# Start-up of the input projection: the first weight block is loaded and split in halves, and the opening order of four engines is rearranged around it

A Trainium2 kernel in raw Bass, reviewed for correctness before it was run.

## The reference

~~~python
import jax
import jax.numpy as jnp
from jax import lax
import numpy as np
D_MODEL = 1024
BATCH = 1
SEQ = 512
DEPTH = 1
ATT_HEADS = 8
ATT_KV_HEADS = 2
ATT_HEAD_DIM = 64
ATT_GROUP = ATT_HEADS // ATT_KV_HEADS
ATT_WIDTH = ATT_HEADS * ATT_HEAD_DIM
ATT_KV_WIDTH = ATT_KV_HEADS * ATT_HEAD_DIM
WINDOW = 128
ATT_BLOCK = 128
DN_HEADS = 4
DN_HEAD_DIM = 128
DN_WIDTH = DN_HEADS * DN_HEAD_DIM
CONV_WIDTH = 4
DN_CHUNK = 64
D_MIX = ATT_WIDTH + DN_WIDTH
IN_SPLITS = (ATT_WIDTH, ATT_KV_WIDTH, ATT_KV_WIDTH, 3 * DN_WIDTH, DN_HEADS, DN_HEADS, DN_WIDTH)
D_IN_PROJ = ATT_WIDTH + 2 * ATT_KV_WIDTH + 4 * DN_WIDTH + 2 * DN_HEADS
PEER_HEADS = 8
N_KEYS = 128
N_EXPERTS = N_KEYS * N_KEYS
PEER_QDIM = 128
PEER_HALF = PEER_QDIM // 2
PEER_TOPK = 16
PEER_TOKEN_BLOCK = 128
EPS = 1e-6
kernel_name = "hybrid_swa_sink_gdn_peer_block"
def rms_norm(x, g):
    xf = x.astype(jnp.float32)
    y = xf * lax.rsqrt(jnp.mean(xf * xf, axis=-1, keepdims=True) + EPS)
    return (y * g.astype(jnp.float32)).astype(x.dtype)
def l2norm(x):
    return x * lax.rsqrt(jnp.sum(x * x, axis=-1, keepdims=True) + EPS)
def sliding_window_sink_attention(q, k, v, sinks):
    B, S = q.shape[0], q.shape[1]
    nb = S // ATT_BLOCK
    f32 = jnp.float32
    qb = q.reshape(B, nb, ATT_BLOCK, ATT_KV_HEADS, ATT_GROUP, ATT_HEAD_DIM).astype(f32)
    def band(t):
        tb = t.reshape(B, nb, ATT_BLOCK, ATT_KV_HEADS, ATT_HEAD_DIM).astype(f32)
        prev = jnp.pad(tb[:, :-1], ((0, 0), (1, 0), (0, 0), (0, 0), (0, 0)))
        return jnp.concatenate([prev, tb], axis=2)
    kb, vb = band(k), band(v)
    s = jnp.einsum('bnqhgd,bnkhd->bnhgqk', qb, kb) * (ATT_HEAD_DIM ** -0.5)
    qi = jnp.arange(ATT_BLOCK)[:, None]
    kj = jnp.arange(2 * ATT_BLOCK)[None, :]
    rel = qi + ATT_BLOCK - kj
    in_window = (rel >= 0) & (rel < WINDOW)
    key_exists = (jnp.arange(nb)[:, None, None] > 0) | (kj[None] >= ATT_BLOCK)
    mask = in_window[None] & key_exists
    s = jnp.where(mask[None, :, None, None], s, -jnp.inf)
    sink = sinks.astype(f32).reshape(ATT_KV_HEADS, ATT_GROUP)[None, None, :, :, None, None]
    m = jnp.maximum(jnp.max(s, axis=-1, keepdims=True), sink)
    p = jnp.exp(s - m)
    denom = jnp.sum(p, axis=-1, keepdims=True) + jnp.exp(sink - m)
    o = jnp.einsum('bnhgqk,bnkhd->bnqhgd', p / denom, vb)
    return o.reshape(B, S, ATT_WIDTH)
def causal_conv_silu(x, w):
    S = x.shape[1]
    xp = jnp.pad(x, ((0, 0), (CONV_WIDTH - 1, 0), (0, 0)))
    y = sum(xp[:, j:j + S] * w[j] for j in range(CONV_WIDTH))
    return jax.nn.silu(y)
def gated_delta_rule(q, k, v, g, beta):
    B, S, H, D = q.shape
    C = DN_CHUNK
    nc = S // C
    f32 = jnp.float32
    def chunks(t):
        return t.reshape(B, nc, C, H, D).transpose(0, 3, 1, 2, 4)
    q, k, v = chunks(q), chunks(k), chunks(v)
    g = g.reshape(B, nc, C, H).transpose(0, 3, 1, 2)
    beta = beta.reshape(B, nc, C, H).transpose(0, 3, 1, 2)
    gc = jnp.cumsum(g, axis=-1)
    causal = jnp.tril(jnp.ones((C, C), dtype=bool))
    strict = jnp.tril(jnp.ones((C, C), dtype=bool), k=-1)
    diff = gc[..., :, None] - gc[..., None, :]
    decay_mat = jnp.where(causal, jnp.exp(jnp.where(causal, diff, 0.0)), 0.0)
    kb = k * beta[..., None]
    m_low = jnp.where(strict, jnp.einsum('bhncd,bhnjd->bhncj', kb, k) * decay_mat, 0.0)
    a_mat = m_low + jnp.eye(C, dtype=f32)
    rhs = jnp.concatenate([v * beta[..., None], kb * jnp.exp(gc)[..., None]], axis=-1)
    sol = lax.linalg.triangular_solve(a_mat, rhs, left_side=True, lower=True, unit_diagonal=True)
    u, w = sol[..., :D], sol[..., D:]
    qk = jnp.where(causal, jnp.einsum('bhncd,bhnjd->bhncj', q, k) * decay_mat, 0.0)
    q_dec = q * jnp.exp(gc)[..., None]
    k_dec = k * jnp.exp(gc[..., -1:] - gc)[..., None]
    chunk_decay = jnp.exp(gc[..., -1])
    def step(state, inp):
        u_c, w_c, qk_c, qd_c, kd_c, cd_c = inp
        v_new = u_c - jnp.einsum('bhcd,bhde->bhce', w_c, state)
        o_c = jnp.einsum('bhcd,bhde->bhce', qd_c, state) + jnp.einsum('bhcj,bhje->bhce', qk_c, v_new)
        state = state * cd_c[..., None, None] + jnp.einsum('bhcd,bhce->bhde', kd_c, v_new)
        return state, o_c
    xs = tuple(jnp.moveaxis(t, 2, 0) for t in (u, w, qk, q_dec, k_dec, chunk_decay))
    init = jnp.zeros((B, H, D, D), dtype=f32)
    _, o = lax.scan(step, init, xs)
    return o.transpose(1, 0, 3, 2, 4).reshape(B, S, H, D)
def peer(xn, w_q, sub_keys, u_tab, v_tab):
    B, S, D = xn.shape
    T = B * S
    xt = xn.reshape(T, D)
    q = (xt @ w_q).reshape(T, PEER_HEADS, 2, PEER_HALF)
    s = jnp.einsum('thpc,hpnc->thpn', q, sub_keys)
    s_top, i_top = lax.top_k(s, PEER_TOPK)
    cand_s = (s_top[:, :, 0, :, None] + s_top[:, :, 1, None, :]).reshape(T, PEER_HEADS, PEER_TOPK * PEER_TOPK)
    cand_i = (i_top[:, :, 0, :, None] * N_KEYS + i_top[:, :, 1, None, :]).reshape(T, PEER_HEADS, PEER_TOPK * PEER_TOPK)
    best_s, pos = lax.top_k(cand_s, PEER_TOPK)
    idx = jnp.take_along_axis(cand_i, pos, axis=-1)
    gate = jax.nn.softmax(best_s.astype(jnp.float32), axis=-1).astype(xn.dtype)
    nblk = T // PEER_TOKEN_BLOCK
    hk = PEER_HEADS * PEER_TOPK
    def block(args):
        xb, ib, gb = args
        act = jax.nn.gelu(jnp.einsum('tkd,td->tk', u_tab[ib], xb), approximate=False)
        return jnp.einsum('tk,tkd->td', act * gb, v_tab[ib])
    out = lax.map(block, (xt.reshape(nblk, PEER_TOKEN_BLOCK, D),
                          idx.reshape(nblk, PEER_TOKEN_BLOCK, hk),
                          gate.reshape(nblk, PEER_TOKEN_BLOCK, hk)))
    return out.reshape(B, S, D)
def hybrid_layer(h, norm_mix_g, w_in, att_q_norm_g, att_k_norm_g, att_sinks, att_out_norm_g,
                 dn_conv_w, dn_a_log, dn_dt_bias, dn_out_norm_g, w_out, norm_ffn_g,
                 peer_w_q, peer_sub_keys, peer_u, peer_v):
    B, S, _ = h.shape
    f32 = jnp.float32
    xn = rms_norm(h, norm_mix_g)
    proj = xn @ w_in
    offs = []
    acc = 0
    for width in IN_SPLITS[:-1]:
        acc += width
        offs.append(acc)
    q_a, k_a, v_a, qkv_d, a_d, b_d, z_d = jnp.split(proj, offs, axis=-1)
    q_a = rms_norm(q_a.reshape(B, S, ATT_HEADS, ATT_HEAD_DIM), att_q_norm_g)
    k_a = rms_norm(k_a.reshape(B, S, ATT_KV_HEADS, ATT_HEAD_DIM), att_k_norm_g)
    v_a = v_a.reshape(B, S, ATT_KV_HEADS, ATT_HEAD_DIM)
    att = sliding_window_sink_attention(q_a, k_a, v_a, att_sinks).astype(h.dtype)
    att = rms_norm(att, att_out_norm_g)
    qkv = causal_conv_silu(qkv_d.astype(f32), dn_conv_w.astype(f32))
    q_d, k_d, v_d = jnp.split(qkv, 3, axis=-1)
    shp = (B, S, DN_HEADS, DN_HEAD_DIM)
    q_d = l2norm(q_d.reshape(shp)) * (DN_HEAD_DIM ** -0.5)
    k_d = l2norm(k_d.reshape(shp))
    v_d = v_d.reshape(shp)
    g = -jnp.exp(dn_a_log.astype(f32)) * jax.nn.softplus(a_d.astype(f32) + dn_dt_bias.astype(f32))
    beta = jax.nn.sigmoid(b_d.astype(f32))
    o = gated_delta_rule(q_d, k_d, v_d, g, beta)
    o = rms_norm(o, dn_out_norm_g) * jax.nn.silu(z_d.astype(f32).reshape(shp))
    dn = o.reshape(B, S, DN_WIDTH).astype(h.dtype)
    h = h + jnp.concatenate([att, dn], axis=-1) @ w_out
    h = h + peer(rms_norm(h, norm_ffn_g), peer_w_q, peer_sub_keys, peer_u, peer_v)
    return h
def setup_inputs(seed: int = 0) -> dict:
    key = jax.random.key(seed)
    ks = jax.random.split(key, 20)
    L = DEPTH
    nrm = jax.random.normal
    dt = jnp.exp(jax.random.uniform(ks[9], (L, DN_HEADS), minval=jnp.log(1e-3), maxval=jnp.log(1e-1)))
    return {
        "x": nrm(ks[0], (BATCH, SEQ, D_MODEL), jnp.float32),
        "norm_mix_g": 1.0 + 0.02 * nrm(ks[1], (L, D_MODEL), jnp.float32),
        "w_in": nrm(ks[2], (L, D_MODEL, D_IN_PROJ), jnp.float32) * D_MODEL ** -0.5,
        "att_q_norm_g": 1.0 + 0.02 * nrm(ks[3], (L, ATT_HEAD_DIM), jnp.float32),
        "att_k_norm_g": 1.0 + 0.02 * nrm(ks[4], (L, ATT_HEAD_DIM), jnp.float32),
        "att_sinks": nrm(ks[5], (L, ATT_HEADS), jnp.float32),
        "att_out_norm_g": 1.0 + 0.02 * nrm(ks[6], (L, ATT_WIDTH), jnp.float32),
        "dn_conv_w": nrm(ks[7], (L, CONV_WIDTH, 3 * DN_WIDTH), jnp.float32) * CONV_WIDTH ** -0.5,
        "dn_a_log": jnp.log(jax.random.uniform(ks[8], (L, DN_HEADS), minval=1.0, maxval=16.0)),
        "dn_dt_bias": dt + jnp.log(-jnp.expm1(-dt)),
        "dn_out_norm_g": 1.0 + 0.02 * nrm(ks[10], (L, DN_HEAD_DIM), jnp.float32),
        "w_out": nrm(ks[11], (L, D_MIX, D_MODEL), jnp.float32) * D_MIX ** -0.5,
        "norm_ffn_g": 1.0 + 0.02 * nrm(ks[12], (L, D_MODEL), jnp.float32),
        "peer_w_q": nrm(ks[13], (L, D_MODEL, PEER_HEADS * PEER_QDIM), jnp.float32) * D_MODEL ** -0.5,
        "peer_sub_keys": nrm(ks[14], (L, PEER_HEADS, 2, N_KEYS, PEER_HALF), jnp.float32) * PEER_HALF ** -0.5,
        "peer_u": nrm(ks[15], (L, N_EXPERTS, D_MODEL), jnp.float32) * D_MODEL ** -0.5,
        "peer_v": nrm(ks[16], (L, N_EXPERTS, D_MODEL), jnp.float32) * D_MODEL ** -0.5,
    }
def reference(x, norm_mix_g, w_in, att_q_norm_g, att_k_norm_g, att_sinks, att_out_norm_g,
              dn_conv_w, dn_a_log, dn_dt_bias, dn_out_norm_g, w_out, norm_ffn_g,
              peer_w_q, peer_sub_keys, peer_u, peer_v):
    h = x
    for l in range(DEPTH):
        h = hybrid_layer(h, norm_mix_g[l], w_in[l], att_q_norm_g[l], att_k_norm_g[l], att_sinks[l],
                         att_out_norm_g[l], dn_conv_w[l], dn_a_log[l], dn_dt_bias[l], dn_out_norm_g[l],
                         w_out[l], norm_ffn_g[l], peer_w_q[l], peer_sub_keys[l], peer_u[l], peer_v[l])
    return h
_drawn_inputs = setup_inputs
def setup_inputs(seed=0):
    import zlib
    import numpy as np
    out = dict(_drawn_inputs(seed))
    spreads = {}
    factors = {'att_q_norm_g': 4.441,
     'att_k_norm_g': 5.587,
     'att_sinks': 3.416,
     'att_out_norm_g': 4.938,
     'dn_out_norm_g': 7.314,
     'norm_ffn_g': 8.0,
     'peer_w_q': 4.865,
     'peer_sub_keys': 4.872,
     'peer_u': 5.362,
     'peer_v': 4.868}
    for name, (base, spread) in spreads.items():
        noise = np.random.default_rng([zlib.crc32(name.encode()), seed]).standard_normal(out[name].shape)
        drawn = base * np.exp(spread * noise) if base else spread * noise
        out[name] = jnp.asarray(drawn.astype(out[name].dtype))
    for name, factor in factors.items():
        out[name] = (out[name] * factor).astype(out[name].dtype)
    return out
~~~

## The kernel before

This version passed the check below.

Parts that the change does not touch are left out, as marked.

~~~python
from contextlib import ExitStack
import concourse.bass as bass
from concourse import mybir
P = 128
T = 512
TB = T // P
D = 1024
KD = D // P
EPS = 1e-6
HD = 64
NH = 8
NKV = 2
GRP = NH // NKV
ATT = NH * HD
KVW = NKV * HD
DH = 128
DN = 4
DNW = DN * DH
TAPS = 4
CH = 64
CT = 3 * DN
W_TOK = ATT + 2 * KVW
# ... lines 23 to 25 left out
W_END = W_Z0 + DNW
PH = 8
NK = 128
HALF = 64
TOPK = 16
HA = PH * TOPK
PAIRS = [(0, 1, 16), (1, 1, 8), (2, 1, 5), (3, 1, 4), (4, 1, 3), (5, 3, 2), (8, 8, 1)]
NPAIR = sum(r * w for _, r, w in PAIRS)
GT = 4
NG = NK // GT
EARLY = 80
NU = 4
TD = T - P
GRP4 = 2
AHEAD = 5
GJ = 2 * GT
BIG = 3.0e38
# ... lines 43 to 45 left out
ALU = mybir.AluOpType
ACT = mybir.ActivationFunctionType
AX = mybir.AxisListType.X
# ... lines 49 to 78 left out
class Memory:
    def __init__(self, nc):
        self.nc, self.live = nc, {}
    def take(self, name, shape, dt=F32, at_end=False):
        size = 4
        for n in shape[1:]:
# ... lines 85 to 150 left out
def input_projection(nc, m, ps, sem, x, norm_mix_g, w_in, conv_w, a_log, dt_bias, q_norm_g, k_norm_g):
    NCONV = 6
# ... lines 153 to 155 left out
    NC_ = len(cols)
    AB, KV, Z1 = NCONV + 3, NCONV + 2, NCONV + 4
    order = [AB, 0, 1, 2, 3, NCONV, NCONV + 1, KV, 4, 5, Z1]
    def at(n, lag):
        return order[n - lag] if 0 <= n - lag < NC_ and order[n - lag] < NCONV else None
    made, ident_ready = sem("masks_made"), 2
    x_in = [sem(f"x_in{b}") for b in range(TB)]
    g_in = sem("mix_gain_in")
    w_ld = [sem("w_in0"), sem("w_in1")]
    small_in = sem("small_in")
    squares, scale, normed, x_hi = sem("x_squares"), sem("x_scale"), sem("x_normed"), sem("x_in_hi")
    w_hi, w_lo, pads = sem("w_in_hi"), sem("w_in_lo"), sem("conv_pads")
    convd, silud, done = sem("conv_done"), sem("silu_done"), sem("proj_done")
    squared, scaled, unit = sem("qk_squared"), sem("qk_scaled"), sem("qk_unit")
    att_sq, att_pow, att_unit = sem("att_squares"), sem("att_pow"), sem("att_unit")
    z1, z2, z3, b2 = sem("gate_z"), sem("gate_softplus"), sem("gate_alog"), sem("gate_beta")
    plink, vlink, alink = sem("proj_pool"), sem("proj_vec"), sem("proj_scal")
    banks = Banks(ps, done, {"act": sem("proj_by_act"), "dve": sem("proj_by_dve")})
    first = [("xT", 0), ("xT", 1), ("tokens", 0), ("xT", 2), ("tokens", 1), ("xT", 3), ("tokens", 2), ("tokens", 3)]
    for what, b in first:
        if what == "xT":
            for half in range(2):
                banks.add(("xT", b, half), "dve")
        else:
            banks.add(("tokens", AB, b), "act")
    for n, c in enumerate(order):
        if c < NCONV:
            for i in range(2):
                banks.add(("conv", c, i), "act")
        elif c != AB:
            for b in range(TB):
                banks.add(("tokens", c, b), "act")
        if at(n, 2) is not None:
            for i in range(2):
# ... lines 190 to 202 left out
    with ExitStack() as ctx:
# ... lines 204 to 219 left out
        ssa = sb("att_ss", [P, TB, NH + NKV])
        qg = sb("att_qg", [P, HD])
        kg = sb("att_kg", [P, HD])
        alog = sb("alog", [P, DN])
        dtb = sb("dtb", [P, DN])
        zz = sb("gate_zz", [P, TB, DN])
        za = sb("gate_za", [P, TB, DN])
        eb = sb("gate_eb", [P, TB, DN])
        kn = sb("att_kn", [P, TB, KVW])
        qn = xn[:].rearrange("p i d -> p (i d)").rearrange("p (b d) -> p b d", b=TB)
        with nc.Block() as block:
            @block.sync
            def _(sp):
                def load_w(n):
                    if n >= 2:
                        sp.wait_ge(w_lo, n - 1)
                    c0, w = cols[order[n]]
                    sp.dma_start(wraw[:, n % 2, :, 0:w], wview[:, :, c0:c0 + w]).then_inc(w_ld[n % 2], 16)
                xv = x[0].rearrange("(b p) d -> b p d", p=P)
                for b in range(TB):
                    sp.dma_start(xs[:, b, :], xv[b]).then_inc(x_in[b], 16)
                    if b == 0:
                        sp.dma_start(gain[:], norm_mix_g[0:1, :].broadcast_to([P, D])).then_inc(g_in, 16)
                    if b == 1:
                        load_w(0)
                load_w(1)
                sp.dma_start(wconv[:].rearrange("p j c -> p (j c)"), conv_w).then_inc(small_in, 16)
                sp.dma_start(alog[:], a_log[0:1, :].broadcast_to([P, DN])).then_inc(small_in, 16)
                sp.dma_start(dtb[:], dt_bias[0:1, :].broadcast_to([P, DN])).then_inc(small_in, 16)
                sp.dma_start(qg[:], q_norm_g[0:1, :].broadcast_to([P, HD])).then_inc(small_in, 16)
                sp.dma_start(kg[:], k_norm_g[0:1, :].broadcast_to([P, HD])).then_inc(small_in, 16)
                for n in range(2, NC_):
                    load_w(n)
            @block.gpsimd
            def _(pool):
                mask_link = build_masks(nc, m, pool, made)
                nc.gpsimd.memset(convin[:, :, :, 0:TAPS - 1], 0.0).then_inc(pads, 1)
                pool.wait_ge(pads, 1)
                link = chain(pool, plink, [0])
                for b in range(TB):
# ... lines 260 to 264 left out
                fill_masks(nc, m, mask_link)
                pool.wait_ge(squared, 2 * DN)
                link(nc.gpsimd.tensor_scalar(ssd[:], ssd[:], EPS, None, ALU.add))
                link(nc.gpsimd.tensor_tensor(ssd[:], ssd[:], m.neg_half[:, 0:1].unsqueeze(2)
                                             .broadcast_to([P, 2 * DN, TB]), ALU.pow))
                nc.gpsimd.tensor_scalar(ssd[:, 0:DN, :], ssd[:, 0:DN, :], DH ** -0.5, None,
                                        ALU.mult).then_inc(scaled, 1)
                pool.wait_ge(att_sq, TB)
                link(nc.gpsimd.tensor_scalar(ssa[:], ssa[:], 1.0 / HD, EPS, ALU.mult, ALU.add))
                nc.gpsimd.tensor_tensor(ssa[:], ssa[:], m.neg_half[:, 0:1].unsqueeze(2)
                                        .broadcast_to([P, TB, NH + NKV]), ALU.pow).then_inc(att_pow, 1)
            @block.scalar
            def _(act):
                link = chain(act, alink, [0])
                def split_w(n):
                    act.wait_ge(w_ld[n % 2], 16 * (n // 2 + 1))
                    if n >= 2:
                        banks.wait_full(act, last(n - 2))
                    w = cols[order[n]][1]
                    nc.scalar.activation(wh[:, n % 2, :, 0:w], wraw[:, n % 2, :, 0:w], ACT.Copy).then_inc(w_hi, 1)
                def square(b):
                    act.wait_ge(x_in[b], 16)
                    if b:
                        act.wait_ge(squares, b)
                    nc.scalar.activation(junk[:], xs[:, b, :], ACT.Square,
                                         accum_out=ss[:, b:b + 1]).then_inc(squares, 1)
                def x_high(b):
                    for half in range(2):
                        g = ("xT", b, half)
                        banks.wait_full(act, g)
                        nc.scalar.activation(xh[:, 4 * half:4 * half + 4, b * P:(b + 1) * P],
                                             banks.bank(g)[:].rearrange("p (k t) -> p k t", k=4),
                                             ACT.Copy).then_inc(x_hi, 1)
                def tok_out(i):
                    for tile in (2 * i, 2 * i + 1):
                        bank = banks.bank(("tok", tile))
                        banks.wait_full(act, ("tok", tile))
                        if tile < 2 * DN:
                            if tile:
                                act.wait_ge(squared, tile)
                            for b in range(TB):
                                v = slice(b * DH, (b + 1) * DH)
                                t = nc.scalar.activation(sq[:, v], bank[:, v], ACT.Square,
                                                         accum_out=ssd[:, tile, b:b + 1])
                            t.then_inc(squared, 1)
                        nc.scalar.activation(m.tok[:, tile, :], bank[:], ACT.Copy).then_inc(banks.taken["act"], 1)
                square(0)
                square(1)
                x_high(0)
                split_w(0)
                square(2)
                square(3)
                for b in range(1, TB):
                    x_high(b)
                split_w(1)
                for n, c in enumerate(order):
                    if c < NCONV:
                        for i in range(2):
                            g = ("conv", c, i)
                            banks.wait_full(act, g)
                            if c >= 2:
                                act.wait_ge(convd, c - 1)
                            elif i == 0:
                                act.wait_ge(pads, 1)
                            nc.scalar.activation(convin[:, c % 2, i, TAPS - 1:], banks.bank(g)[:],
                                                 ACT.Copy).then_inc(banks.taken["act"], 1)
                    else:
                        for b in range(TB):
                            g = ("tokens", c, b)
# ... lines 334 to 348 left out
                    if n == 1:
                        act.wait_ge(small_in, 5 * 16)
                        nc.scalar.activation(alog[:], alog[:], ACT.Exp).then_inc(z3, 1)
                        banks.wait_taken(act, ("tokens", AB, TB - 1))
                        nc.scalar.activation(eb[:], m.ab[:, :, DN:], ACT.Exp, scale=-1.0).then_inc(b2, 1)
                        act.wait_ge(z1, 1)
# ... lines 355 to 361 left out
                    if n == 3:
                        banks.wait_taken(act, ("tokens", AB, TB - 1))
                        front = m.z[:, :, 0:zc - 2 * DN]
                        nc.scalar.activation(front, front, ACT.Silu)
                    if at(n, 2) is not None:
                        tok_out(at(n, 2))
                    if n in (8, 9):
                        for i in range(4):
                            g = ("unitT", 4 * (n - 8) + i)
                            banks.wait_full(act, g)
                            nc.scalar.activation(m.unitT[:, g[1], :], banks.bank(g)[:],
                                                 ACT.Copy).then_inc(banks.taken["act"], 1)
                tok_out(NCONV - 1)
            @block.vector
            def _(dve):
                link = chain(dve, vlink, [0])
                def split_w(n):
                    dve.wait_ge(w_hi, n + 1)
                    w = cols[order[n]][1]
                    nc.vector.tensor_tensor(wl[:, n % 2, :, 0:w], wraw[:, n % 2, :, 0:w],
                                            wh[:, n % 2, :, 0:w].bitcast(F32), ALU.subtract).then_inc(w_lo, 1)
                def x_low(b):
                    for half in range(2):
                        g = ("xT", b, half)
                        dve.wait_ge(x_hi, 2 * b + half + 1)
                        v = (slice(None), slice(4 * half, 4 * half + 4), slice(b * P, (b + 1) * P))
                        nc.vector.tensor_tensor(xl[v], banks.bank(g)[:].rearrange("p (k t) -> p k t", k=4),
                                                xh[v].bitcast(F32), ALU.subtract).then_inc(banks.taken["dve"], 1)
                def x_norm(b):
                    dve.wait_ge(scale, b + 1)
                    if b >= 2:
                        banks.wait_full(dve, ("xT", b - 2, 1))
                    nc.vector.scalar_tensor_tensor(xn[:, b % 2, :], xs[:, b, :], ss[:, b:b + 1], gain[:],
                                                   ALU.mult, ALU.mult).then_inc(normed, 1)
                dve.wait_ge(g_in, 16)
                x_norm(0)
                x_norm(1)
                x_low(0)
                split_w(0)
                for b in range(2, TB):
                    x_norm(b)
                    x_low(b - 1)
                x_low(TB - 1)
                split_w(1)
                dve.wait_ge(small_in, 5 * 16)
                for n, c in enumerate(order):
                    if c < NCONV:
                        banks.wait_taken(dve, ("conv", c, 1))
                        if c >= 2:
                            banks.wait_full(dve, ("tok", 2 * (c - 2) + 1))
                        for j in range(TAPS):
                            for i in range(2):
                                w, out = wconv[:, j, 2 * c + i:2 * c + i + 1], convT[:, c % 2, i, :]
                                if j == 0:
                                    t = nc.vector.tensor_scalar(out, convin[:, c % 2, i, 0:T], w, None, ALU.mult)
                                else:
                                    t = nc.vector.scalar_tensor_tensor(out, convin[:, c % 2, i, j:j + T], w, out,
                                                                       ALU.mult, ALU.add)
# ... lines 420 to 424 left out
                    if n == 0:
                        banks.wait_taken(dve, ("tokens", AB, TB - 1))
                        nc.vector.tensor_tensor(zz[:], m.ab[:, :, 0:DN], dtb[:].unsqueeze(1).broadcast_to([P, TB, DN]),
                                                ALU.add).then_inc(z1, 1)
# ... lines 429 to 445 left out
                    if n == 8:
                        banks.wait_taken(dve, ("tokens", KV, TB - 1))
                        for b in range(TB):
                            if b:
# ... lines 450 to 465 left out
                                                         ALU.mult))
                            qh = qn[:, b, :].rearrange("p (h d) -> p h d", d=HD)
                            nc.vector.tensor_tensor(qh, qh, qg[:].unsqueeze(1).broadcast_to([P, NH, HD]), ALU.mult)
                            nc.vector.tensor_tensor(kv, kv, kg[:].unsqueeze(1).broadcast_to([P, NKV, HD]),
                                                    ALU.mult).then_inc(att_unit, 1)
                for b in range(TB):
                    banks.wait_full(dve, ("attq", b))
                    nc.vector.tensor_scalar(m.attqT[:, :, b * P:(b + 1) * P],
                                            banks.bank(("attq", b))[:].rearrange("p (g t) -> p g t", g=GRP),
                                            HD ** -0.5, None, ALU.mult).then_inc(banks.taken["dve"], 1)
                    banks.wait_full(dve, ("attk", b))
                    nc.vector.tensor_copy(m.attkT[:, b * P:(b + 1) * P],
                                          banks.bank(("attk", b))[:, 0:P]).then_inc(banks.taken["dve"], 1)
            @block.tensor
            def _(pe):
                def three_passes(bank, lh, ll, rh, rl):
                    for k in range(KD):
                        nc.tensor.matmul(bank, lh(k), rh(k), start=(k == 0), stop=False)
                        nc.tensor.matmul(bank, lh(k), rl(k), start=False, stop=False)
                        t = nc.tensor.matmul(bank, ll(k), rh(k), start=False, stop=(k == KD - 1))
                    t.then_inc(done, 1)
                def tokens(n, b):
                    c, q = order[n], n % 2
                    g, w = ("tokens", c, b), cols[c][1]
                    banks.wait_free(pe, g)
                    v = slice(b * P, (b + 1) * P)
                    three_passes(banks.bank(g)[:, 0:w], lambda k: xh[:, k, v], lambda k: xl[:, k, v],
                                 lambda k: wh[:, q, k, 0:w], lambda k: wl[:, q, k, 0:w])
                def tok_turn(i):
                    pe.wait_ge(silud, i + 1)
                    for j in range(2):
                        g = ("tok", 2 * i + j)
                        banks.wait_free(pe, g)
                        for b in range(TB):
                            t = nc.tensor.transpose(banks.bank(g)[:, b * P:(b + 1) * P],
                                                    convT[:, i % 2, j, b * P:(b + 1) * P], m.ident[:])
                        t.then_inc(done, 1)
                pe.wait_ge(made, ident_ready)
                for what, b in first:
                    if what == "xT":
                        pe.wait_ge(normed, b + 1)
                        for half in range(2):
                            g = ("xT", b, half)
                            banks.wait_free(pe, g)
                            for k in range(4):
                                kk = 4 * half + k
                                t = nc.tensor.transpose(banks.bank(g)[:, k * P:(k + 1) * P],
                                                        xn[:, b % 2, kk * P:(kk + 1) * P], m.ident[:])
                            t.then_inc(done, 1)
                    else:
                        pe.wait_ge(w_lo, 1)
                        banks.wait_taken(pe, ("xT", b, 1))
                        tokens(0, b)
                for n, c in enumerate(order):
                    pe.wait_ge(w_lo, n + 1)
                    q = n % 2
                    if c < NCONV:
                        for i in range(2):
                            g = ("conv", c, i)
                            banks.wait_free(pe, g)
                            v = slice(i * P, (i + 1) * P)
                            three_passes(banks.bank(g)[:], lambda k: wh[:, q, k, v], lambda k: wl[:, q, k, v],
                                         lambda k: xh[:, k, :], lambda k: xl[:, k, :])
                    elif n:
                        for b in range(TB):
                            tokens(n, b)
                    if at(n, 2) is not None:
                        tok_turn(at(n, 2))
                    if n in (8, 9):
                        for i in range(4):
# ... lines 536 to 552 left out
def prepare_mixers(nc, m, ps, sem, sinks, att_out_g, w_att_in, w_out):
# ... lines 554 to 571 left out
    LV = range(1, 6)
# ... lines 573 to 585 left out
    with ExitStack() as ctx:
# ... lines 587 to 596 left out
        XT, WT = dec, decT
# ... lines 598 to 607 left out
        with nc.Block() as block:
# ... lines 609 to 740 left out
            def _(act):
# ... lines 742 to 747 left out
                def pT_copies(b):
                    for i in range(4):
# ... lines 750 to 754 left out
                        lo = 0 if b else 1
                        nc.scalar.activation(out[:, :, lo:], src[:, :, lo:], ACT.Copy).then_inc(p_out, 1)
                def att_square(b):
                    act.wait_ge(att_o, b + 1)
                    nc.scalar.activation(aj[:], ao[:], ACT.Square, accum_out=ass[:, b:b + 1]).then_inc(att_ss, 1)
                act.wait_ge(cols, 1)
                nc.scalar.activation(egc[:], gc[:], ACT.Exp).then_inc(col_exp, 1)
                for b in range(TB):
# ... lines 763 to 769 left out
                for l in LV:
                    for b in range(TB):
                        g = ("WT", b, l)
                        banks.wait_full(act, g)
                        if l > 1:
                            banks.wait_full(act, ("ZT", b, l - 1))
                        nc.scalar.activation(WT[:, b], h4(banks.bank(g)[:]), ACT.Copy).then_inc(banks.taken["act"], 1)
                    if l >= 3:
                        att_square(l - 3)
# ... lines 779 to 781 left out
                for b in range(TB):
                    for q in range(P // CH):
                        g = ("wT", b, q)
                        banks.wait_full(act, g)
                        nc.scalar.activation(m.wqT[:, b, :, 3 * q * CH:(3 * q + 1) * CH],
                                             banks.bank(g)[:, 0:DN * CH].rearrange("p (h c) -> p h c", h=DN),
                                             ACT.Copy).then_inc(banks.taken["act"], 1)
                    if b == 0:
                        att_square(TB - 1)
# ... lines 791 to 822 left out
            def _(dve):
# ... lines 824 to 857 left out
                nc.vector.tensor_scalar(ngc[:], gc[:, 0], -1.0, None, ALU.mult)
                nc.vector.tensor_tensor(gc[:, 1], gc[:, 1], gc[:, 0], ALU.subtract).then_inc(cols, 1)
                dve.wait_ge(col_exp, 1)
                nc.vector.tensor_tensor(bec[:], m.beta[:], egc[:, 0], ALU.mult).then_inc(banks.taken["dve"], 1)
# ... lines 862 to 870 left out
                def start(b):
                    dve.wait_ge(level_0_in, b + 1)
                    nc.vector.tensor_tensor(X[:, b], idb, lev[:, 0, b], ALU.subtract).then_inc(x0, 1)
                    banks.wait_full(dve, ("B0T", b))
                    nc.vector.scalar_tensor_tensor(XT[:, b], h4(banks.bank(("B0T", b))[:]), -1.0, idb,
# ... lines 876 to 904 left out
                for l in LV:
                    for b in range(TB):
                        banks.wait_full(dve, ("ZT", b, l))
                        if l < 5:
                            nc.vector.tensor_tensor(X[:, b], X[:, b], h4(banks.bank(("Z", b, l))[:]),
                                                    ALU.subtract).then_inc(banks.taken["dve"], 1)
                        nc.vector.tensor_tensor(XT[:, b], XT[:, b], h4(banks.bank(("ZT", b, l))[:]),
                                                ALU.subtract).then_inc(banks.taken["dve"], 1)
                    if l >= 3:
                        att_norm(l - 3)
# ... lines 915 to 930 left out
def recurrence(nc, m, ps, sem, wa_in, w_out_in, w_q_in, w_out, w_q, dn_out_g, x):
    NC = T // CH
    KA = ATT // P
# ... lines 934 to 939 left out
    FIRST_C, IN_WS = 1, 3
# ... lines 941 to 949 left out
    with ExitStack() as ctx:
        sb = m.mem.local(ctx)
        S = sb("state", [P, 2, DN, P])
# ... lines 953 to 965 left out
        with nc.Block() as block:
# ... lines 967 to 1028 left out
            def _(dve):
# ... lines 1030 to 1041 left out
                def att_low(b):
                    g = ("attT", b)
                    dve.wait_ge(att_hi, b + 1)
                    nc.vector.tensor_tensor(atl[:, :, b * P:(b + 1) * P], k4(banks.bank(g)[:]),
                                            ath[:, :, b * P:(b + 1) * P].bitcast(F32),
                                            ALU.subtract).then_inc(banks.taken["dve"], 1)
                def w_low(i):
                    dve.wait_ge(wa_hi, i + 1)
                    for k in range(KA):
                        nc.vector.tensor_tensor(wal[:, i, k, :], m.w_raw[i][:, k, :], wah[:, i, k, :].bitcast(F32),
                                                ALU.subtract).then_inc(wa_lo, 1)
                def add_x(n):
                    half, b = groups[n][1:]
# ... lines 1055 to 1058 left out
                for c in range(NC):
                    b, q = c // 2, c % 2
                    r = slice(q * CH, (q + 1) * CH)
                    if c:
                        dve.wait_ge(ws_done, c)
                        if c >= 2:
                            dve.wait_ge(o_done, c - 1)
                        nc.vector.tensor_tensor(vnew[r], m.u[r, b], r4(bX[q][:])[r], ALU.subtract).then_inc(v_new, 1)
                    if c == 1:
                        dve.wait_ge(dg_in, 16)
# ... lines 1069 to 1113 left out
            def _(act):
                for tb in range(TB):
                    g = ("attT", tb)
                    banks.wait_full(act, g)
                    nc.scalar.activation(ath[:, :, tb * P:(tb + 1) * P], k4(banks.bank(g)[:]),
                                         ACT.Copy).then_inc(att_hi, 1)
                for i in range(2):
                    act.wait_ge(wa_in[i], 16)
                    nc.scalar.activation(wah[:, i], m.w_raw[i][:, 0:KA], ACT.Copy).then_inc(wa_hi, 1)
                for c in range(NC):
                    b, q = c // 2, c % 2
                    r = slice(q * CH, (q + 1) * CH)
                    if c:
                        act.wait_ge(ws_done, c)
                        nc.scalar.activation(ot[r, b, :], bX[q][(1 - q) * CH:(2 - q) * CH, :],
                                             ACT.Copy).then_inc(o_state, 1)
                    if q == 1:
                        act.wait_ge(o_out, c + 1)
# ... lines 1132 to 1134 left out
                    if c == 3:
                        act.wait_ge(w_out_in[0], 16)
                        nc.scalar.activation(m.w_first[:, 0], m.w_raw[0][:, KA:], ACT.Copy).then_inc(first_hi, 1)
class Selection:
    PARTS = 13
# ... lines 1140 to 1174 left out
    def rows(self, off, r, w):
        return self.cand[:, :, off:off + r * w].rearrange("p h (r w) -> p h r w", w=w)
    def first(self, a, r, w):
        return self.top[:, 0, :, a:a + r].unsqueeze(3).broadcast_to([P, PH, r, w])
    def second(self, r, w):
# ... lines 1180 to 1197 left out
    def part(self, dve, b, part):
# ... lines 1199 to 1243 left out
        elif part == 6:
# ... lines 1245 to 1250 left out
            nc.vector.tensor_tensor(self.best[:], self.best[:], self.bc(self.zsum[:].unsqueeze(2), TOPK),
                                    ALU.subtract).then_inc(self.subbed, 1)
        elif part == 7:
            nc.vector.tensor_copy(self.posf[:], self.pos[:])
# ... lines 1255 to 1294 left out
def output_projection(nc, m, ps, sem, w_out_in, w_q_in, early_u_in, u_t, norm_ffn_g, w_q, keys, h_dram, sel, nxt):
# ... lines 1296 to 1300 left out
    KO = ATT // P
    TH = T // 2
# ... lines 1303 to 1321 left out
    with ExitStack() as ctx:
# ... lines 1323 to 1337 left out
        with nc.Block() as block:
            @block.sync
            def _(sp):
                sp.dma_start(gain[:], norm_ffn_g[0:1, :].broadcast_to([P, D])).then_inc(g_in, 16)
                v = w_q[0].rearrange("(k p) n -> p k n", p=P)
                for i in range(2):
                    if i:
                        sp.wait_ge(w_lo, 1)
                    sp.dma_start(raw[i], v[:, i * KO:(i + 1) * KO, T:]).then_inc(w_q_in[1], 16)
                for i in range(2):
# ... lines 1348 to 1354 left out
            def _(pe):
                def turn(g, src, at):
# ... lines 1357 to 1361 left out
                    t.then_inc(done, 1)
                def product(out, ks, lh, ll, rh, rl):
                    for k in ks:
                        nc.tensor.matmul(out, lh(k), rh(k), start=(k == 0), stop=False)
# ... lines 1366 to 1368 left out
                def hidden(g):
                    half, b = g[1:]
                    w = [m.w_first[:, 0], m.w_first[:, 1]]
                    if half:
                        pe.wait_ge(w_lo, 1)
                        w = [wh[:, place(1)], wl[:, place(1)]]
                    banks.wait_taken(pe, ("mixT", b))
                    banks.wait_free(pe, g)
                    v = slice(b * P, (b + 1) * P)
                    product(banks.bank(g)[:], range(KO), lambda k: mixh[:, k, v], lambda k: mixl[:, k, v],
                            lambda k: w[0][:, k, :], lambda k: w[1][:, k, :]).then_inc(done, 1)
                def queries(g):
                    th, j = g[1:]
                    pe.wait_ge(w_lo, 3 if j < 2 else 5)
                    banks.wait_taken(pe, ("xT", 2 * th + 1, 1))
                    banks.wait_free(pe, g)
                    for e in range(2):
# ... lines 1386 to 1425 left out
            def _(act):
                def split_w(i):
                    if i < 2:
                        act.wait_ge(w_out_in[i], 16 * (i + 1))
                    else:
                        act.wait_ge(w_q_in[i // 2 - 1], 2 * 16)
                    if i >= 4:
                        banks.wait_full(act, ("h", 1, TB - 1))
                    nc.scalar.activation(wh[:, place(i)], raw[i % 4], ACT.Copy).then_inc(w_hi, 1)
                def square(b):
                    banks.wait_taken(act, ("h", 1, b))
                    nc.scalar.activation(xn[:, b, :], m.acc[:, b, :], ACT.Square,
                                         accum_out=ss[:, b:b + 1]).then_inc(squares, 1)
                def x_high(b):
                    for half in range(2):
                        banks.wait_full(act, ("xT", b, half))
                        nc.scalar.activation(part(m.xh, b, half), k4(banks.bank(("xT", b, half))[:]),
                                             ACT.Copy).then_inc(x_hi, 1)
                def query_out(th, j):
                    g = ("q", th, j)
                    banks.wait_full(act, g)
                    nc.scalar.activation(qT[:, 2 * j:2 * j + 2, th * TH:(th + 1) * TH],
                                         banks.bank(g)[:].rearrange("p (e t) -> p e t", e=2),
                                         ACT.Copy).then_inc(banks.taken["act"], 1)
                def scores_out(b):
                    for hh in range(2):
                        g = ("s", b, 0, hh)
                        banks.wait_full(act, g)
                        nc.scalar.activation(m.s[:, b, 0, 4 * hh:4 * hh + 4, :],
                                             banks.bank(g)[:].rearrange("p (h n) -> p h n", h=4),
                                             ACT.Copy).then_inc(banks.taken["act"], 1)
                for b in range(TB):
                    banks.wait_full(act, ("mixT", b))
                    nc.scalar.activation(mixh[:, :, b * P:(b + 1) * P], k4(banks.bank(("mixT", b))[:]),
                                         ACT.Copy).then_inc(mix_hi, 1)
                split_w(1)
                split_w(2)
# ... lines 1463 to 1477 left out
                for j in range(4):
                    query_out(1, j)
                    if j == 2:
                        for i in range(2):
                            act.wait_ge(early_u_in[i], 16)
                            banks.wait_full(act, ("q", 1, 1))
                            nc.scalar.activation(uh[:, i, :], m.u_raw[i], ACT.Copy).then_inc(nxt.u_hi, 1)
                scores_out(2)
                scores_out(3)
# ... lines 1487 to 1496 left out
            def _(dve):
                def split_w(i):
                    dve.wait_ge(w_hi, i)
                    nc.vector.tensor_tensor(wl[:, place(i)], raw[i % 4], wh[:, place(i)].bitcast(F32),
                                            ALU.subtract).then_inc(w_lo, 1)
                def add_h(half, b):
                    g = ("h", half, b)
# ... lines 1504 to 1506 left out
                def rows(b):
                    dve.wait_ge(scale, b + 1)
                    nc.vector.scalar_tensor_tensor(xn[:, b, :], m.acc[:, b, :], ss[:, b:b + 1], gain[:],
                                                   ALU.mult, ALU.mult).then_inc(normed, 1)
                def x_low(b):
                    for half in range(2):
                        dve.wait_ge(x_hi, 2 * b + half + 1)
                        nc.vector.tensor_tensor(part(m.xl, b, half), k4(banks.bank(("xT", b, half))[:]),
                                                part(m.xh, b, half).bitcast(F32),
                                                ALU.subtract).then_inc(banks.taken["dve"], 1)
                def query_out(th, j):
                    g = ("q", th, j)
# ... lines 1519 to 1529 left out
                for b in range(TB):
                    dve.wait_ge(mix_hi, b + 1)
                    v = (slice(None), slice(None), slice(b * P, (b + 1) * P))
                    nc.vector.tensor_tensor(mixl[v], k4(banks.bank(("mixT", b))[:]), mixh[v].bitcast(F32),
                                            ALU.subtract).then_inc(banks.taken["dve"], 1)
                split_w(1)
                add_h(0, 0)
# ... lines 1537 to 1565 left out
                for i in range(2):
                    dve.wait_ge(nxt.u_hi, i + 1)
                    nc.vector.tensor_tensor(ul[:, i, :], m.u_raw[i], uh[:, i, :].bitcast(F32),
                                            ALU.subtract).then_inc(nxt.u_lo, 1)
                scores_out(2)
                scores_out(3)
class Gathered:
# ... lines 1573 to 1581 left out
    def slot(self, k):
        return self.slots[k % len(self.slots)]
    def cols(self, g):
        return slice(GRP4 * (g % 2), GRP4 * (g % 2) + GRP4)
    def fetch(self, pool, k):
# ... lines 1587 to 1589 left out
        pool.indirect_dma_start(self.slot(k), None, self.table, bass.IndirectOffsetOnAxis(
            ap=self.sidx[:, k:k + 1], axis=0)).then_inc(self.landed[k % n], 16)
    def dot(self, dve, k):
        n = len(self.slots)
# ... lines 1594 to 1636 left out
def routing(nc, m, ps, sem, u_in, next_u, u_t, v_rows, gates, gelus, pairs_of_0, steps, sel, nxt):
# ... lines 1638 to 1642 left out
    BT = 8
    NBT = P // BT
    RING = 3
    ST = 16
    BATCHES = [(b, k) for b in range(1, TB) for k in range(NBT)]
    NB_ = len(BATCHES)
    LAST = 5
    FIRST = EARLY - NB_ - LAST
# ... lines 1651 to 1885 left out
def experts(nc, m, ps, sem, u_in, u_t, v_rows, gates, gelus, h_dram, out, pairs_of_0, before, steps, nxt):
    NV, NG2, NA = 4, 4, 4
    BODY = GJ
    NM = (NK - EARLY) // BODY
    NT = NK // BODY
    NMT = NM * BODY
    LAG = 2
# ... lines 1893 to 2090 left out
def hybrid_layer(nc, a, out):
    gates = nc.dram_tensor("gates", [NK // GJ, NK, TD, GJ], F32, kind="Internal").ap()
    gelus = nc.dram_tensor("early_gelus", [EARLY, P, TD], F32, kind="Internal").ap()
    h_dram = nc.dram_tensor("h_spill", [P, TB, D], F32, kind="Internal").ap()
    with ExitStack() as ctx:
        sem = lambda name: ctx.enter_context(nc.semaphore(name))
        ps = [ctx.enter_context(nc.psum_tensor(f"bank{i}", [P, 512], F32)) for i in range(8)]
# ... lines 2098 to 2174 left out
def kernel(**inputs):
# ... lines 2176 to 2185 left out
    for name, value in a.items():
        value = np.ascontiguousarray(value)
        arrays["in_" + name] = value
        aps[name] = nc.dram_tensor("in_" + name, value.shape, mybir.dt.from_np(value.dtype),
                                   kind="ExternalInput").ap()
    out = nc.dram_tensor("out_0", (1, T, D), F32, kind="ExternalOutput").ap()
# ... lines 2192 to 2195 left out
~~~

## The change

The change lets the tensor engine start its first token product sooner. The `AB` weight block is fetched right after the first x block and the gain, as two k-halves. ACT and DVE split each half into high and low parts as it lands, and the first product waits for the second half only when it reaches k = 4. The `first` list and the ACT and DVE sequences move `tokens 0` ahead of `xT 1`, and the weight counts shift by one for the extra half.

~~~diff
--- before.py
+++ after.py
@@ -170,9 +170,9 @@
     att_sq, att_pow, att_unit = sem("att_squares"), sem("att_pow"), sem("att_unit")
     z1, z2, z3, b2 = sem("gate_z"), sem("gate_softplus"), sem("gate_alog"), sem("gate_beta")
     plink, vlink, alink = sem("proj_pool"), sem("proj_vec"), sem("proj_scal")
     banks = Banks(ps, done, {"act": sem("proj_by_act"), "dve": sem("proj_by_dve")})
-    first = [("xT", 0), ("xT", 1), ("tokens", 0), ("xT", 2), ("tokens", 1), ("xT", 3), ("tokens", 2), ("tokens", 3)]
+    first = [("xT", 0), ("tokens", 0), ("xT", 1), ("xT", 2), ("tokens", 1), ("xT", 3), ("tokens", 2), ("tokens", 3)]
     for what, b in first:
         if what == "xT":
             for half in range(2):
                 banks.add(("xT", b, half), "dve")
@@ -231,18 +231,20 @@
             @block.sync
             def _(sp):
                 def load_w(n):
                     if n >= 2:
-                        sp.wait_ge(w_lo, n - 1)
+                        sp.wait_ge(w_lo, n)
                     c0, w = cols[order[n]]
                     sp.dma_start(wraw[:, n % 2, :, 0:w], wview[:, :, c0:c0 + w]).then_inc(w_ld[n % 2], 16)
                 xv = x[0].rearrange("(b p) d -> b p d", p=P)
                 for b in range(TB):
                     sp.dma_start(xs[:, b, :], xv[b]).then_inc(x_in[b], 16)
                     if b == 0:
                         sp.dma_start(gain[:], norm_mix_g[0:1, :].broadcast_to([P, D])).then_inc(g_in, 16)
-                    if b == 1:
-                        load_w(0)
+                        c0, w = cols[AB]
+                        for half, landed in enumerate((w_ld[1], w_ld[0])):
+                            k = slice(4 * half, 4 * half + 4)
+                            sp.dma_start(wraw[:, 0, k, 0:w], wview[:, k, c0:c0 + w]).then_inc(landed, 16)
                 load_w(1)
                 sp.dma_start(wconv[:].rearrange("p j c -> p (j c)"), conv_w).then_inc(small_in, 16)
                 sp.dma_start(alog[:], a_log[0:1, :].broadcast_to([P, DN])).then_inc(small_in, 16)
                 sp.dma_start(dtb[:], dt_bias[0:1, :].broadcast_to([P, DN])).then_inc(small_in, 16)
@@ -276,9 +278,9 @@
             @block.scalar
             def _(act):
                 link = chain(act, alink, [0])
                 def split_w(n):
-                    act.wait_ge(w_ld[n % 2], 16 * (n // 2 + 1))
+                    act.wait_ge(w_ld[n % 2], 16 * (n // 2 + 1 + n % 2))
                     if n >= 2:
                         banks.wait_full(act, last(n - 2))
                     w = cols[order[n]][1]
                     nc.scalar.activation(wh[:, n % 2, :, 0:w], wraw[:, n % 2, :, 0:w], ACT.Copy).then_inc(w_hi, 1)
@@ -307,16 +309,21 @@
                                 t = nc.scalar.activation(sq[:, v], bank[:, v], ACT.Square,
                                                          accum_out=ssd[:, tile, b:b + 1])
                             t.then_inc(squared, 1)
                         nc.scalar.activation(m.tok[:, tile, :], bank[:], ACT.Copy).then_inc(banks.taken["act"], 1)
+                w = cols[AB][1]
                 square(0)
+                act.wait_ge(w_ld[1], 16)
+                nc.scalar.activation(wh[:, 0, 0:4, 0:w], wraw[:, 0, 0:4, 0:w], ACT.Copy).then_inc(w_hi, 1)
+                x_high(0)
+                act.wait_ge(w_ld[0], 16)
+                nc.scalar.activation(wh[:, 0, 4:, 0:w], wraw[:, 0, 4:, 0:w], ACT.Copy).then_inc(w_hi, 1)
                 square(1)
-                x_high(0)
-                split_w(0)
                 square(2)
+                x_high(1)
                 square(3)
-                for b in range(1, TB):
-                    x_high(b)
+                x_high(2)
+                x_high(3)
                 split_w(1)
                 for n, c in enumerate(order):
                     if c < NCONV:
                         for i in range(2):
@@ -375,9 +382,9 @@
             @block.vector
             def _(dve):
                 link = chain(dve, vlink, [0])
                 def split_w(n):
-                    dve.wait_ge(w_hi, n + 1)
+                    dve.wait_ge(w_hi, n + 2)
                     w = cols[order[n]][1]
                     nc.vector.tensor_tensor(wl[:, n % 2, :, 0:w], wraw[:, n % 2, :, 0:w],
                                             wh[:, n % 2, :, 0:w].bitcast(F32), ALU.subtract).then_inc(w_lo, 1)
                 def x_low(b):
@@ -393,16 +400,23 @@
                         banks.wait_full(dve, ("xT", b - 2, 1))
                     nc.vector.scalar_tensor_tensor(xn[:, b % 2, :], xs[:, b, :], ss[:, b:b + 1], gain[:],
                                                    ALU.mult, ALU.mult).then_inc(normed, 1)
                 dve.wait_ge(g_in, 16)
+                def half_low(half):
+                    k, w = slice(4 * half, 4 * half + 4), cols[AB][1]
+                    dve.wait_ge(w_hi, half + 1)
+                    nc.vector.tensor_tensor(wl[:, 0, k, 0:w], wraw[:, 0, k, 0:w], wh[:, 0, k, 0:w].bitcast(F32),
+                                            ALU.subtract).then_inc(w_lo, 1)
                 x_norm(0)
+                half_low(0)
+                x_low(0)
+                half_low(1)
                 x_norm(1)
-                x_low(0)
-                split_w(0)
-                for b in range(2, TB):
-                    x_norm(b)
-                    x_low(b - 1)
-                x_low(TB - 1)
+                x_norm(2)
+                x_low(1)
+                x_norm(3)
+                x_low(2)
+                x_low(3)
                 split_w(1)
                 dve.wait_ge(small_in, 5 * 16)
                 for n, c in enumerate(order):
                     if c < NCONV:
@@ -477,10 +491,12 @@
                     nc.vector.tensor_copy(m.attkT[:, b * P:(b + 1) * P],
                                           banks.bank(("attk", b))[:, 0:P]).then_inc(banks.taken["dve"], 1)
             @block.tensor
             def _(pe):
-                def three_passes(bank, lh, ll, rh, rl):
+                def three_passes(bank, lh, ll, rh, rl, more=False):
                     for k in range(KD):
+                        if k == 4 and more:
+                            pe.wait_ge(w_lo, 2)
                         nc.tensor.matmul(bank, lh(k), rh(k), start=(k == 0), stop=False)
                         nc.tensor.matmul(bank, lh(k), rl(k), start=False, stop=False)
                         t = nc.tensor.matmul(bank, ll(k), rh(k), start=False, stop=(k == KD - 1))
                     t.then_inc(done, 1)
@@ -489,9 +505,9 @@
                     g, w = ("tokens", c, b), cols[c][1]
                     banks.wait_free(pe, g)
                     v = slice(b * P, (b + 1) * P)
                     three_passes(banks.bank(g)[:, 0:w], lambda k: xh[:, k, v], lambda k: xl[:, k, v],
-                                 lambda k: wh[:, q, k, 0:w], lambda k: wl[:, q, k, 0:w])
+                                 lambda k: wh[:, q, k, 0:w], lambda k: wl[:, q, k, 0:w], more=(n == 0 and b == 0))
                 def tok_turn(i):
                     pe.wait_ge(silud, i + 1)
                     for j in range(2):
                         g = ("tok", 2 * i + j)
@@ -516,9 +532,9 @@
                         pe.wait_ge(w_lo, 1)
                         banks.wait_taken(pe, ("xT", b, 1))
                         tokens(0, b)
                 for n, c in enumerate(order):
-                    pe.wait_ge(w_lo, n + 1)
+                    pe.wait_ge(w_lo, n + 2)
                     q = n % 2
                     if c < NCONV:
                         for i in range(2):
                             g = ("conv", c, i)
~~~

## The check

The check is the build for the chip, then a run in the instruction-level simulator with its race detector on. The run must end, and the outputs must be finite and agree with the reference within bounds. The ways it can end:

A. it passes
B. a data race: two accesses to the same memory (SBUF, PSUM or DRAM) that nothing orders, a PSUM bank conflict among them
C. a semaphore race: a wait that different increments can meet, or an increment or clear that is not ordered with a wait and can change what the wait sees
D. deadlock or hang: instructions wait on each other for ever, whether the build finds the cycle, the simulator stops, or the run times out
E. NaN or inf turns up in an output or on the way
F. wrong values: finite, but they differ from the reference by more than the check allows
G. a read of memory that was never written or still holds another tile's data, or an access out of bounds
H. the build refuses the kernel: no space, an operand or instruction that the hardware rules do not allow, or a check of the builder such as low-precision accumulation
I. the chip stops the program with an error

## The review, before the run

**Weight-split counts.** The two halves raise `w_hi` to 1 and 2, and `split_w(n)` for n ≥ 1 raises it to n+2. DVE waits `half + 1` for the halves and `n + 2` after, which matches. `w_lo` follows the same numbering.
- `load_w(n)` overwrites block n-2 and waits `w_lo >= n`: 2 for n = 2 (both halves subtracted), 3 for n = 3. Safe.
- PE waits `w_lo >= 1` before `tokens(0, 0)`, 2 at `k == 4 and more`, and `n + 2` in the main loop. Tokens 1 to 3 inherit the 2 because PE runs in order. Safe.
- ACT rewrites `wh[:, n % 2]` only after `banks.wait_full(act, last(n - 2))`, and PE had waited for `w_lo` before that product. Safe.

**Banks.** If groups go round the eight banks in `add` order, xT0 holds 0–1, tokens0 2, xT1 3–4, xT2 5–6 and tokens1 7. Then xT3 reuses 0–1, tokens2 reuses 2 and tokens3 reuses 3. PE walks the same `first` list that fed `banks.add`, so `done` counts agree. DVE still takes xT in order 0 to 3, and ACT takes tokens in order.

**Deadlock.** Each link resolves:
- tokens0 needs `x_low(0)` and both `half_low` calls; all three precede `x_norm(1)` on DVE. The second ACT half needs only its DMA and `x_high(0)`.
- `x_norm(3)` needs xT1 full and scale 4. PE reaches xT1 after tokens0, and `square(3)` follows `x_high(1)`, which needs only xT1.
- tokens2 needs ACT to take tokens0. That happens after `x_high(3)` and `split_w(1)`, and neither needs tokens2.

No cycle was found.

**xn, xh and xl reuse.** `x_norm(2)` and `x_norm(3)` still wait for the transpose that read the same `xn` half. `x_hi` keeps its order 0 to 3. Shapes and slices of the halves agree on all three engines. The numerics are the same three products.

**DMA completion semaphores: the least trusted place.** Before, `load_w(0)` and `load_w(2)` shared `w_ld[0]`, but `load_w(2)` was issued only after `w_lo >= 1`, hence after ACT's wait for 16 had passed. At most one transfer per semaphore was outstanding.

Now `enumerate((w_ld[1], w_ld[0]))` puts the first `AB` half on `w_ld[1]`. The same SP stream later runs `load_w(1)`, which also does `.then_inc(w_ld[n % 2], 16)` on `w_ld[1]`. Its guard is `if n >= 2:`, so it waits for nothing. Between the two stand only the second half and the x loads, none with a wait. Both transfers can be in flight, each bringing 16.

ACT then does `act.wait_ge(w_ld[1], 16)` and reads `wraw[:, 0, 0:4, 0:w]`. The 16 can come from the half, from `load_w(1)`, or from a mixture. The DMA page of the Trainium skill says that transfers from one issuing engine need not finish in order, and warns that two in flight on one semaphore can satisfy the earlier one's wait too soon. Issue order on SP therefore does not close this.

The later wait for 32 in `split_w(1)` is sound, since it needs both transfers. `w_ld[0]` is also sound: its second user, `load_w(2)`, waits for `w_lo >= 2`, which follows ACT's wait for the second half.

The rest of the code avoids this pattern. `x_in` has one semaphore per block though all come from SP, and `small_in` is waited for only at its full total of 80. Only a detector that takes transfers of one queue as finishing in order would let this through. A data-race report on `wraw` from the same cause is less likely than a report on the semaphore.

Chances: A 20%, B 6%, C 68%, D 2%, E 0.5%, F 1%, G 1%, H 1%, I 0.5%.
Forecast: C

## The result

The version failed with a semaphore race.

~~~text
SemaphoreRace: Activation (I-219) waits for semaphore $107 w_in1 >= 16, which can be met by SP (I-95) (incremented it to 16) and also by SP (I-100) (incremented it to 32): on hardware the wait may pass after either.
~~~

## The repair

A later version passed the same check. Against the failing version:

~~~diff
--- before.py
+++ after.py
@@ -238,18 +238,19 @@
                 xv = x[0].rearrange("(b p) d -> b p d", p=P)
                 for b in range(TB):
                     sp.dma_start(xs[:, b, :], xv[b]).then_inc(x_in[b], 16)
                     if b == 0:
                         sp.dma_start(gain[:], norm_mix_g[0:1, :].broadcast_to([P, D])).then_inc(g_in, 16)
                         c0, w = cols[AB]
                         for half, landed in enumerate((w_ld[1], w_ld[0])):
                             k = slice(4 * half, 4 * half + 4)
                             sp.dma_start(wraw[:, 0, k, 0:w], wview[:, k, c0:c0 + w]).then_inc(landed, 16)
+                sp.wait_ge(w_hi, 1)
                 load_w(1)
                 sp.dma_start(wconv[:].rearrange("p j c -> p (j c)"), conv_w).then_inc(small_in, 16)
                 sp.dma_start(alog[:], a_log[0:1, :].broadcast_to([P, DN])).then_inc(small_in, 16)
                 sp.dma_start(dtb[:], dt_bias[0:1, :].broadcast_to([P, DN])).then_inc(small_in, 16)
                 sp.dma_start(qg[:], q_norm_g[0:1, :].broadcast_to([P, HD])).then_inc(small_in, 16)
                 sp.dma_start(kg[:], k_norm_g[0:1, :].broadcast_to([P, HD])).then_inc(small_in, 16)
                 for n in range(2, NC_):
                     load_w(n)
             @block.gpsimd
~~~

## Why

**The fault.** The change lets two SP transfers be in flight at once on `w_ld[1]`, the semaphore named `w_in1` in `w_ld = [sem("w_in0"), sem("w_in1")]`.

The first is the first k-half of the `AB` block. `for half, landed in enumerate((w_ld[1], w_ld[0])):` pairs half 0 with `w_ld[1]`, and the transfer ends in `.then_inc(landed, 16)`.

The second is `load_w(1)`, which ends in `.then_inc(w_ld[n % 2], 16)` with n = 1. Its guard is `if n >= 2:`, so it waits for nothing. Nothing else on SP between the two waits either.

ACT waits between those increments by value only: `act.wait_ge(w_ld[1], 16)`, before it copies `wraw[:, 0, 0:4, 0:w]`. No line makes SP hold `load_w(1)` until that wait has passed. ACT may therefore pass on half 0's 16, on increments from `load_w(1)`, or on a mixture.

**The message.** The SP stream from the half on is: half 0, half 1, x block 1, x block 2, x block 3, `load_w(1)`. That puts `load_w(1)` five instructions after half 0, which matches I-95 and I-100 if each transfer takes one number. The values match too: the first two increments on `w_in1` bring it to 16 and then 32. I-219 is the opening ACT wait, because the only other early ACT wait on `w_ld[1]`, in `split_w(1)`, asks for 16 * (0 + 1 + 1) = 32.

**Why the version before passed.** There `w_ld[1]` first carried `load_w(1)`. Its next user, `load_w(3)`, waited for `w_lo` to reach 2, which follows ACT's wait for 16. One transfer at a time was outstanding on the semaphore. Splitting block 0 and borrowing `w_ld[1]` for a half broke that rule for the one load whose guard is empty.

**The repair.** The whole diff is one line, `sp.wait_ge(w_hi, 1)`, placed before `load_w(1)`. The first increment of `w_hi` comes from ACT's copy of half 0, which stands after `act.wait_ge(w_ld[1], 16)` in ACT's order. When SP passes the new wait, ACT has already passed its own, so only half 0 can have supplied the 16. This is a cure, since it orders the second increment after the wait.

It adds no cycle. ACT reaches that copy after `square(0)` and needs only x block 0 and half 0, both issued by SP earlier. The later wait for 32 needs both transfers and was sound already.

`w_ld[0]` needed nothing. Its second user, `load_w(2)`, waits for `w_lo` to reach 2, which follows ACT's wait for half 1. The reordered `first` list, the shifted `w_hi` and `w_lo` counts and the `more` wait on PE stand unchanged in the passing version, so they are not part of the fault.

**Not settled.** No timing is shown, so what the later issue of `load_w(1)` and the small loads behind it costs is unknown. Whether ACT ever read stale bytes in the failing run is not shown.

## On a chip

It could do harm: the DMA page of the Trainium skill says that two transfers in flight on one semaphore can fill the earlier one's wait before all of its data has landed, and ACT would then split stale bytes of `wraw`. Since that page has a transfer over 128 partitions use all 16 engines, and each engine post its increment only after its own earlier writes, one engine would have to finish `load_w(1)` while another still owed part of half 0, so by the code's spacing the window looks narrow. No chip run is shown.

## The review in hindsight

The review was right in letter and in place. The deciding step was to list the users of `w_ld[1]` after the change and ask what holds the second one back: "Its guard is `if n >= 2:`, so it waits for nothing." It then refused to count SP issue order as completion order, on the strength of the DMA page, and saw that the wait for 16 could be met by either transfer. It also cleared `w_ld[0]` and the wait for 32, and the one-line repair bears out both.

One sentence claims too much: "The rest of the code avoids this pattern." It is backed there by two semaphores only, `x_in` and `small_in`, while large parts of the kernel are left out.

## What to carry to other kernels

When a load is split in parts and a part borrows an existing semaphore, list every transfer that increments that semaphore and find, for each wait below the final total, the line that keeps the next transfer from being issued until the wait has passed or the transfers it counts have landed. Look first at the trips a guard exempts, such as the first two under `if n >= 2:`, because their safety rested on being the first users. Issue order on one queue is not such a line. Look instead for a wait, before the next transfer is issued, on the full count of the transfers before it or on something the waiter does after its own wait, or for a semaphore of its own for each transfer in flight.
